# A change to a kernel

A Trainium2 kernel in raw Bass. Each change is traced through the code before it is run; then its result is given, and at the end why.

## The inputs

From the reference program:

~~~python
D_MODEL = 1024
BATCH = 1
SEQ = 512
DEPTH = 2
N_A_LAYERS = DEPTH // 2
N_B_LAYERS = DEPTH - N_A_LAYERS
D_FF = 2816
RMS_EPS = 1e-6
RWKV_HEAD_DIM = 64
RWKV_HEADS = D_MODEL // RWKV_HEAD_DIM
D_DECAY_LORA = 64
D_AAA_LORA = 64
D_MV_LORA = 32
D_GATE_LORA = 64
GN_EPS = 64e-5
DIL_GROUPS = ((128, 1), (512, 4), (2048, 16))
N_GROUPS = len(DIL_GROUPS)
ATTN_HEAD_DIM = 64
ATTN_HEADS = D_MODEL // ATTN_HEAD_DIM
Q_WIDTH = N_GROUPS * ATTN_HEADS * ATTN_HEAD_DIM
NEG_INF = -1e30
kernel_name = "rwkv7_yoco_dilated_macaron"
_drawn_inputs = setup_inputs
def setup_inputs(seed: int = 0) -> dict:
    key = jax.random.key(seed)
    ks = iter(jax.random.split(key, 40))
    f32 = jnp.float32
    D, F, NA, NB = D_MODEL, D_FF, N_A_LAYERS, N_B_LAYERS
    H, N = RWKV_HEADS, RWKV_HEAD_DIM
    def nrm(shape, scale):
        return jax.random.normal(next(ks), shape, f32) * scale
    def gain(shape):
        return 1.0 + nrm(shape, 0.02)
    def unif(shape, lo, hi):
        return jax.random.uniform(next(ks), shape, f32, lo, hi)
    return {
        "x": nrm((BATCH, SEQ, D), 1.0),
        "ffn_norm": gain((DEPTH, 2, D)),
        "ffn_w_in": nrm((DEPTH, 2, D, 2 * F), D ** -0.5),
        "ffn_w_out": nrm((DEPTH, 2, F, D), F ** -0.5),
        "mix_norm": gain((DEPTH, D)),
        "rwkv_mu": unif((NA, 6, D), 0.0, 1.0),
        "rwkv_w_rkv": nrm((NA, 3, D, D), D ** -0.5),
        "rwkv_w0": unif((NA, D), -5.0, -1.0),
        "rwkv_w1": nrm((NA, D, D_DECAY_LORA), D ** -0.5),
        "rwkv_w2": nrm((NA, D_DECAY_LORA, D), 0.1 * D_DECAY_LORA ** -0.5),
        "rwkv_a0": nrm((NA, D), 0.1),
        "rwkv_a1": nrm((NA, D, D_AAA_LORA), D ** -0.5),
        "rwkv_a2": nrm((NA, D_AAA_LORA, D), 0.5 * D_AAA_LORA ** -0.5),
        "rwkv_v0": 1.0 + nrm((NA - 1, D), 0.1),
        "rwkv_v1": nrm((NA - 1, D, D_MV_LORA), D ** -0.5),
        "rwkv_v2": nrm((NA - 1, D_MV_LORA, D), 0.5 * D_MV_LORA ** -0.5),
        "rwkv_g1": nrm((NA, D, D_GATE_LORA), D ** -0.5),
        "rwkv_g2": nrm((NA, D_GATE_LORA, D), D_GATE_LORA ** -0.5),
        "rwkv_k_k": 0.85 + nrm((NA, D), 0.05),
        "rwkv_k_a": 1.0 + nrm((NA, D), 0.05),
        "rwkv_r_k": nrm((NA, H, N), 0.1),
        "rwkv_ln_w": gain((NA, D)),
        "rwkv_ln_b": nrm((NA, D), 0.02),
        "rwkv_w_o": nrm((NA, D, D), D ** -0.5),
        "kv_norm": gain((D,)),
        "w_kv": nrm((D, 2 * Q_WIDTH), D ** -0.5),
        "k_norm": gain((N_GROUPS, ATTN_HEAD_DIM)),
        "attn_w_q": nrm((NB, D, Q_WIDTH), D ** -0.5),
        "q_norm": gain((NB, N_GROUPS, ATTN_HEAD_DIM)),
        "attn_w_o": nrm((NB, ATTN_HEADS * ATTN_HEAD_DIM, D), (ATTN_HEADS * ATTN_HEAD_DIM) ** -0.5),
    }
def setup_inputs(seed=0):
    import zlib
    import numpy as np
    out = dict(_drawn_inputs(seed))
    spreads = {}
    factors = {'ffn_norm': 3.323,
     'mix_norm': 2.884,
     'rwkv_w1': 8.0,
     'rwkv_w2': 8.0,
     'rwkv_k_k': 3.06,
     'rwkv_ln_w': 5.329,
     'rwkv_ln_b': 5.223,
     'kv_norm': 8.0,
     'k_norm': 8.0,
     'q_norm': 8.0}
    for name, (base, spread) in spreads.items():
        noise = np.random.default_rng([zlib.crc32(name.encode()), seed]).standard_normal(out[name].shape)
        drawn = base * np.exp(spread * noise) if base else spread * noise
        out[name] = __import__('jax').numpy.asarray(drawn.astype(out[name].dtype))
    for name, factor in factors.items():
        out[name] = (out[name] * factor).astype(out[name].dtype)
    return out
~~~

## The kernel

This version passes the check below. Parts that the changes do not touch are left out, as marked.

~~~python
from contextlib import ExitStack
import numpy as np
import concourse.bass as bass
from concourse import mybir
F32 = mybir.dt.float32
F32R = mybir.dt.float32r
ALU = mybir.AluOpType
ACT = mybir.ActivationFunctionType
AX = mybir.AxisListType
BF16 = mybir.dt.bfloat16
NEG = -1e30
P = 128
SLOTS = 4
LEAD = SLOTS - 1
CHUNK = 1024
# ... lines 16 to 33 left out
def rwkv_steps(pairs, chunks):
    order = []
    for entry in ORDER.split():
        place, n = entry.split(".")
        at = max(place.find("+"), place.find("-"))
# ... lines 39 to 49 left out
    last = max(steps.index(("s", pairs - 1, chunks - 1)), steps.index(("gp", pairs - 2, 0)),
               steps.index(("ytp", pairs - 2, 0)))
# ... lines 52 to 56 left out
def build(nc, a, out, lo=0, upto=99):
    x_in = a["x"]
    _, T, D = x_in.shape
    KT = D // P
    FF = a["ffn_w_out"].shape[2]
    FT = FF // P
    TB = T // P
    EPS = 1e-6
    GROUPS = FT // 2
    G_CHUNKS = KT // 2
    FFN_CHUNKS = GROUPS * G_CHUNKS + FT
    assert T == 512 and D == 1024 and FT % 2 == 0 and GROUPS % 2 == 1 and (FT - 2) % SLOTS == 0
    ctx = ExitStack()
    with ctx:
        def sb(name, shape, dt=F32):
            return ctx.enter_context(nc.sbuf_tensor(name, shape, dt))
        def sem(name):
            return ctx.enter_context(nc.semaphore(name))
        GN_EPS = 64e-5
        psum = ctx.enter_context(nc.psum_tensor("bank", [P, 8, 512], F32))
        bank = [psum[:, i, :] for i in range(8)]
        def tensors(stack, **shapes):
            return [stack.enter_context(nc.sbuf_tensor(n, [P, *sh], dt)) for n, (sh, dt) in shapes.items()]
        CH, HD = 64, 64
        NC, UNITS = T // CH, 2 * TB
        K_SQ_AT = 3 * KT * P + 32 + KT * (T + 1) + 12 * T
        C2_GAP = K_SQ_AT - 2 * NC * 2 * CH - (5 * T + 4 * NC * (CH + 1) + 5 * CH + 40 + 4 * NC + 2 * NC * CH + T
                                              + NC * CH + 2 * NC * 2 * CH + KT * CH)
        x, w_hi, ident, ones, par, stat, umask, lmask, ident2, head_ind = tensors(
            ctx, x=((KT, T), F32), w_hi=((SLOTS, CHUNK), F32R), ident=((P,), F32), ones=((P,), F32),
            par=((256,), F32), stat=((4, 16), F32), umask=((2, P), F32), lmask=((LEVELS, CH), F32), ident2=((CH,), F32),
            head_ind=((KT, 2 * KT), F32))
        (w_raw,) = tensors(ctx, w_raw=((SLOTS, CHUNK), F32))
        with ExitStack() as c:
# ... lines 91 to 103 stand in the diff
            with ExitStack() as c1:
                lora_wa, lora_g, _, h, mixed, mix_hi, mix_lo, k_sq = tensors(
                    c1, lora_wa=((2, KT, P), F32), lora_g=((KT, P), F32), c1_gap=((32,), F32), h=((KT, T + 1), F32), mixed=((4, T), F32),
                    mix_hi=((4, T), F32R), mix_lo=((4, T), F32R), k_sq=((KT, T), F32))
            with ExitStack() as c2:
                (tw, ta, dec, undec, resets, pcum, yt, ysq, ys, state, decayed, zs, cst, bs, units_k, ktok, inv_u, ln_w, bv,
                 _, ar, sel, ucum, kk, tk, pend) = tensors(
                    c2, tw=((T,), F32), ta=((T,), F32), dec=((NC, CH + 1), F32), undec=((NC, CH + 1), F32),
# ... lines 112 to 122 left out
        NG = a["k_norm"].shape[0]
        HEADS = D // HD
        with ExitStack() as c:
# ... lines 126 to 133 left out
            with ExitStack() as c4:
                stage, raw, raw_sq, group_stat = tensors(
# ... lines 136 to 145 left out
        k_dram = nc.dram_tensor("k_dram", (NG, KT, P, T), F32, kind="Internal").ap()
        v_dram = nc.dram_tensor("v_dram", (NG, TB, P, D), F32, kind="Internal").ap()
        PAR = {}
# ... lines 149 to 163 left out
        for i, (name, _) in enumerate(vectors):
            PAR[name] = i * KT
        ROWS_A = P // KT
        def col(name, k):
            return par[:, PAR[name] + k:PAR[name] + k + 1]
# ... lines 169 to 196 left out
        S = {name: sem(f"rwkv_{name}") for name in EVENTS}
# ... lines 198 to 207 left out
        w_landed = [[sem(f"w_landed{i}_{h}") for h in range(2)] for i in range(SLOTS)]
        w_hi_ready = sem("w_hi_ready")
        w_lo_ready = sem("w_lo_ready")
        w_used = sem("w_used")
# ... lines 212 to 223 left out
        rstd_step = sem("rstd_step")
        squares_spread = sem("squares_spread")
        gate_scaled = sem("gate_scaled")
# ... lines 227 to 232 stand in the diff
        y_turned = sem("y_turned")
        y_ready = sem("y_ready")
# ... lines 235 to 250 stand in the diff
        def plus(const, i, step):
            return const if i is None else i * step + const
        def load_chunk(sp, c, halves, i=None, step=0):
            s = c % SLOTS
            if i is not None or c >= SLOTS:
                sp.wait_ge(w_lo_ready, plus(c - SLOTS + 1, i, step))
            for h, (src, place) in enumerate(halves):
                sp.dma_start(place(w_raw[:, s, :]), src).then_inc(w_landed[s][h], 16)
        def row_halves(src):
            return [(src[:, h * 512:(h + 1) * 512], lambda slot, h=h: slot[:, h * 512:(h + 1) * 512])
                    for h in range(2)]
        def column_halves(srcs):
            return [(src, lambda slot, h=h: slot.rearrange("p (kt n) -> p kt n", kt=2)[:, :, h * 256:(h + 1) * 256])
                    for h, src in enumerate(srcs)]
        def split_hi(act, c, i=None, step=0):
            s = c % SLOTS
            for h in range(2):
                act.wait_ge(w_landed[s][h], plus((c // SLOTS + 1) * 16, i, step * 16 // SLOTS))
            if i is not None or c >= SLOTS:
                act.wait_ge(w_used, plus(c - SLOTS + 1, i, step))
            act.activation(w_hi[:, s, :], w_raw[:, s, :], ACT.Copy).then_inc(w_hi_ready, 1)
        def split_lo(pool, c, i=None, step=0):
            s = c % SLOTS
            pool.wait_ge(w_hi_ready, plus(c + 1, i, step))
            pool.tensor_tensor(w_lo[:, s, :], w_raw[:, s, :], w_hi[:, s, :].bitcast(F32),
                               ALU.subtract).then_inc(w_lo_ready, 1)
        def split_hi_run(act, c, n):
            if n >= 2 * SLOTS:
                with act.Fori(0, n // SLOTS) as i:
                    for u in range(SLOTS):
                        split_hi(act, c + u, i, SLOTS)
                c, n = c + n // SLOTS * SLOTS, n % SLOTS
            for u in range(n):
                split_hi(act, c + u)
        def split_lo_run(pool, c, n):
            if n >= 2 * SLOTS:
                with pool.Fori(0, n // SLOTS) as i:
                    for u in range(SLOTS):
                        split_lo(pool, c + u, i, SLOTS)
                c, n = c + n // SLOTS * SLOTS, n % SLOTS
            for u in range(n):
                split_lo(pool, c + u)
        def products(pe, o, s, w0, x_hi, x_lo, start, stop):
            hi, lo = w_hi[:, s, w0:w0 + P], w_lo[:, s, w0:w0 + P]
            pe.matmul(o, hi, x_hi, start=start, stop=False)
            pe.matmul(o, hi, x_lo, start=False, stop=False)
            return pe.matmul(o, lo, x_hi, start=False, stop=stop)
        def products_turned(pe, o, s, w0, x_hi, x_lo, start, stop):
            hi, lo = w_hi[:, s, w0:w0 + 512], w_lo[:, s, w0:w0 + 512]
# ... lines 300 to 325 left out
                dve.scalar_tensor_tensor(xg_lo[:, m], x[:, m], col(ph["gain"], m), xg_hi[:, m].bitcast(F32),
                                         ALU.mult, ALU.subtract).then_inc(xg_lo_ready, 1)
# ... lines 328 to 355 left out
        def update_act(act, ph, first=0, end=KT):
# ... lines 357 to 372 left out
        def mean_square_pe(pe, ph, b):
# ... lines 374 to 376 left out
            ts = slice(b * P, (b + 1) * P) if b < TB else slice(b - TB, T, TB)
# ... lines 378 to 380 left out
        def spread_squares_pe(pe, ph):
# ... lines 382 to 385 left out
            pe.matmul(bank[7][:, :], ones[:, :], ssq[:, :], start=True, stop=True).then_inc(squares_spread, 1)
        def rstd_dve(dve, ph):
# ... lines 388 to 391 left out
            dve.tensor_scalar(rstd[:, :], bank[7][:, :], 1.0 / D, EPS, ALU.mult, ALU.add).then_inc(rstd_step, 1)
            dve.wait_ge(rstd_step, 2 * n + 1)
            dve.reciprocal(rstd[:, :], rstd[:, :]).then_inc(rstd_step, 1)
        def rstd_act(act, ph):
            act.wait_ge(rstd_step, 2 * (ph["rstd"] + 1))
            act.activation(rstd[:, :], rstd[:, :], ACT.Sqrt).then_inc(rstd_ready, 1)
# ... lines 398 to 402 left out
        def columns_dve(dve, ph):
# ... lines 404 to 406 left out
            dve.tensor_scalar(stat[:, 0, 0:n], bank[7][:, 0:n], 1.0 / D, EPS,
                              ALU.mult, ALU.add).then_inc(var_ready, 1)
            dve.wait_ge(var_ready, st + 1)
            dve.reciprocal(stat[:, 1, 0:n], stat[:, 0, 0:n]).then_inc(inv_ready, 1)
            if ph is not mix0:
                return
            dve.wait_ge(root_ready, st + 1)
            for b in range(TB):
                dve.tensor_scalar(diag[:, b], ident[:, :], stat[:, 2, b:b + 1], None,
                                  ALU.mult).then_inc(diag_ready, 1)
        def columns_act(act, ph):
# ... lines 418 to 525 stand in the diff
                            pe.wait_ge(xg_lo_ready, KT * ph["prep"] + place(ph, k) + 1)
                        for m in range(4):
                            if first and k == 0:
                                pe.wait_ge(x_new, KT * ph["x"] + place(ph, m) + 1)
                            if half == 1 and k == 0 and m == 3:
                                pe.wait_ge(rstd_step, 2 * ph["rstd"] + 1)
                            last = products(pe, bank[4 * half + m][:, :], s, kk * 512 + m * P,
                                            xg_hi[:, k], xg_lo[:, k], k == 0, k == KT - 1)
# ... lines 534 to 570 stand in the diff
            load_chunks(range(1))
            for first, n, v in PAR_LOADS:
                sp.dma_start(par_rows[first % P:first % P + n * KT, first // P, :],
                             v.rearrange("(k p) -> k p", p=P)).then_inc(par_landed, 16)
            for i, v in enumerate((a["k_norm"], a["q_norm"][0])):
                row = PAR_QK - P + i * NG
                for half in range(2):
                    sp.dma_start(par_rows[row:row + NG, 1, half * HD:(half + 1) * HD], v).then_inc(par_landed, 16)
            load_chunks(range(1, G_CHUNKS))
# ... lines 580 to 598 left out
        def start_act(act):
# ... lines 600 to 602 left out
            act.activation(par[:, 0:P], bank[0][:, 0:P], ACT.Copy).then_inc(par_ready, 1)
            act.activation(par[:, P:P + rows_b], bank[1][:, 0:rows_b], ACT.Copy).then_inc(par_ready, 1)
            act.wait_ge(par_ready, 2)
        HD = 64
        PAIRS_H = D // P
        CH = 64
        NC = T // CH
# ... lines 610 to 613 left out
        RING = 4
# ... lines 615 to 954 left out
        LEVEL_BANK = 3
# ... lines 956 to 1199 left out
            done(dve.tensor_tensor(x_even, x_even, level_columns(l, psum[:, LEVEL_BANK:LEVEL_BANK + 2, 0:P]), ALU.add), "xs")
# ... lines 1201 to 1397 left out
            read_work(dve.tensor_tensor(ys[:, :], ys[:, :], work_bank(q, "gate")[:, :], ALU.mult), q, "gate")
# ... lines 1399 to 1523 left out
        COLS = 512
        HALVES = D // COLS
# ... lines 1526 to 1533 left out
        KV_GROUPS = [(kind, g, hf) for gs in ((0,), tuple(range(1, NG))) for kind in "kv" for g in gs for hf in range(HALVES)]
# ... lines 1535 to 1582 left out
                dve.scalar_tensor_tensor(regrouped(xg_lo[:, k]), strided(x[:, k]), col(ph["gain"], k),
                                         regrouped(xg_hi[:, k].bitcast(F32)), ALU.mult, ALU.subtract).then_inc(xg_lo_ready, 1)
# ... lines 1585 to 1754 left out
        UNITS_A = [(q, f, half) for q in range(PAIRS_H) for f in range(2) for half in range(2)]
# ... lines 1756 to 1772 left out
        def attn_consts_dve(dve):
# ... lines 1774 to 1782 left out
            chain(dve.tensor_tensor(masks_f[:, 2].rearrange("p (j r) -> p j r", r=TB),
                                    masks_f[:, 0].rearrange("p (j r) -> p j r", r=TB),
                                    penalty[:, :].unsqueeze(1).to_broadcast([P, P // TB, TB]), ALU.add))
            chain(dve.tensor_copy(ident_bf[:, :], ident[:, :]))
            causal, band, dilated = range(3)
            for i, parts in enumerate([(None, causal, band, causal), (band, causal, band, causal),
                                       (causal, dilated) * 2, (causal, dilated) * 2]):
                for j, part in enumerate(parts):
                    dst = masks_bf[:, i, j * P:(j + 1) * P]
                    chain(dve.memset(dst, NEG) if part is None else dve.tensor_copy(dst, masks_f[:, part]))
# ... lines 1793 to 1799 stand in the diff
                load_wo(sp, ph, j)
            sp.wait_ge(w_used, ph["c0"] + len(Q_GROUPS) * QKV_CHUNKS)
            for q in range(PAIRS_H):
                if q >= 2:
                    sp.wait_ge(pv_done, 4 * (q - 1))
# ... lines 1805 to 1811 stand in the diff
            k, first = j % SLOTS * 2, 0 if j >= SLOTS else COLS
            load_chunk(sp, ph["c0"] + len(Q_GROUPS) * QKV_CHUNKS + j, [
                (a["attn_w_o"][0, (k + kk) * P:(k + kk + 1) * P, first:first + COLS],
                 lambda slot, kk=kk: slot[:, kk * COLS:(kk + 1) * COLS]) for kk in range(2)])
        def score_bank(i, hh):
            return bank[2 * (i % 2) + hh]
# ... lines 1818 to 1825 stand in the diff
                pe.matmul(score_bank(i, hh)[:, :], ident_bf[:, :], masks_bf[:, 2 * f + half], start=True, stop=False)
            for b in (2 * half, 2 * half + 1):
                blk = slice(b * P, (b + 1) * P)
# ... lines 1829 to 1832 left out
                for g, (k0, k1) in parts:
                    at = (b % 2) * 256 + (P if g == 2 or f == 0 and b == 0 else 0)
                    for hh in range(2):
                        rows = slice(hh * HD, (hh + 1) * HD)
# ... lines 1837 to 1839 left out
                        if b % 2 == 1 and g != 1:
                            last.then_inc(scores_done, 1)
        def turn_pe(pe, i):
            for hh in range(2):
                if i >= 1:
                    pe.wait_ge(turn_read[hh], i)
                pe.wait_ge(p_ready, 4 * i + 2 * hh + 2)
# ... lines 1847 to 1850 left out
        def pv_pe(pe, i):
            q, f, half = UNITS_A[i]
            if half == 0:
                if q >= 1:
# ... lines 1855 to 1862 stand in the diff
                b = 2 * half + e
                for kb in range(2):
                    if f == 0 and b == 0 and kb == 0:
                        continue
                    for hh in range(2):
                        cols = slice(hh * HD, (hh + 1) * HD)
# ... lines 1869 to 1871 left out
            last.then_inc(pv_done, 1)
        def spread_weights_pe(pe, q):
            pe.wait_ge(spread_source, 2 * (q + 1))
            if q == 1:
                pe.wait_ge(picked_done, 2 * TB)
            if q >= 2:
                pe.wait_ge(weighted, 3 * (q - 2) + 2)
# ... lines 1879 to 1882 left out
            last.then_inc(w_spread, 1)
        BATCHES = ((0, HEADS - 2, 0, 7), (HEADS - 2, HEADS, 2 * HEADS - 4, 3))
        def convert_pe(pe, n):
# ... lines 1886 to 1889 left out
            last.then_inc(converted, 1)
        def pick_dve(dve, n):
            h0, h1, at, to = BATCHES[n]
            cols = 2 * (h1 - h0)
            dve.wait_ge(converted, n + 1)
# ... lines 1895 to 1898 left out
        def differences_dve(dve, n):
            h0, h1, at, _ = BATCHES[n]
# ... lines 1901 to 1913 left out
        def weights_dve(dve, n):
            h0, h1, at, _ = BATCHES[n]
# ... lines 1916 to 2119 left out
        c, u, p, st, ssqs, cols, rstds, outs, ffns, before = 0, 0, 0, 0, 0, 0, 0, 0, 0, None
        for ph in plan:
# ... lines 2122 to 2152 left out
        CHUNKS = c
# ... lines 2154 to 2200 left out
_INS = ["x", "ffn_norm", "ffn_w_in", "ffn_w_out", "mix_norm", "rwkv_mu", "rwkv_w_rkv", "rwkv_w0", "rwkv_w1",
        "rwkv_w2", "rwkv_a0", "rwkv_a1", "rwkv_a2", "rwkv_g1", "rwkv_g2", "rwkv_k_k", "rwkv_k_a", "rwkv_r_k",
        "rwkv_ln_w", "rwkv_ln_b", "rwkv_w_o", "kv_norm", "w_kv", "k_norm", "attn_w_q", "q_norm", "attn_w_o"]
# ... lines 2204 to 2210 stand in the diff
        args[name] = nc.dram_tensor(f"in_{name}", arrays[f"in_{name}"].shape, F32, kind="ExternalInput").ap()
    out = nc.dram_tensor("out_x", inputs["x"].shape, F32, kind="ExternalOutput").ap()
    build(nc, args, out)
    return run_bass_kernel_spmd(nc, [arrays], core_ids=[0]).results[0]["out_x"]
~~~

## The check

Each version is built for the chip and then run in the instruction-level simulator with its race detector on. The run must end, and the outputs must be finite and agree with the reference within bounds. A version can fail by a data race, a semaphore race, a deadlock, NaN or inf, wrong values, a read of memory that it has not written, or a refusal by the build. The simulator fills memory that was never written with NaN and refuses most reads of bytes that still belong to an earlier tile.

## Change 1, to the kernel above

~~~diff
--- before.py
+++ after.py
@@ -91,13 +91,27 @@
             units_b, inv_g, _, bk, inv_x = tensors(
                 c, units_b=((2, NC, 3 * CH), F32), inv_g=((T // 2,), F32), units_gap=((3 * T // 2,), F32),
                 bk=((2, NC, 2, CH), F32), inv_x=((T,), F32))
-        w_lo, square, ssq, rstd, diag = tensors(
-            ctx, w_lo=((SLOTS, CHUNK), F32R), square=((2, T), F32), ssq=((T,), F32), rstd=((T,), F32),
-            diag=((TB, P), F32))
+        (w_lo,) = tensors(ctx, w_lo=((SLOTS, CHUNK), F32R))
         with ExitStack() as c:
-            xg_hi, xg_lo, hid_hi, hid_lo, gate, up = tensors(
-                c, xg_hi=((KT, T), F32R), xg_lo=((KT, T), F32R), hid_hi=((FT, T), F32R), hid_lo=((FT, T), F32R),
-                gate=((2, T), F32), up=((2, T), F32))
+            (hid_first,) = tensors(c, hid_first=((2, 2, T), F32R))
+        square, ssq, diag, rstd = tensors(
+            ctx, square=((2, T), F32), ssq=((T,), F32), diag=((TB, P), F32), rstd=((T,), F32))
+        HT, KP = T // 2, KT // 2
+        with ExitStack() as c:
+            with ExitStack() as c1:
+                xg_hi, xg_lo = tensors(c1, xg_hi=((KT, T), F32R), xg_lo=((KT, T), F32R))
+            (hid,) = tensors(c, hid=((FT, T), F32))
+            with ExitStack() as c1:
+                xa, xs = tensors(c1, xa=((KP, 2, T), F32), xs=((3, KP, HT), F32))
+            with ExitStack() as c1:
+                (hid_hl,) = tensors(c1, hid_hl=((2, SLOTS, T), F32R))
+            xa_lo, xs_lo, xa_hi, xs_hi = tensors(
+                c, xa_lo=((KP, 2, T), F32R), xs_lo=((3, KP, HT), F32R), xa_hi=((KP, 2, T), F32R), xs_hi=((3, KP, HT), F32R))
+            with ExitStack() as c1:
+                (wt,) = tensors(c1, wt=((SLOTS, 3, 2, P), F32))
+            wt_lo, wt_hi, gate, up, part = tensors(
+                c, wt_lo=((SLOTS, 3, 2, P), F32R), wt_hi=((SLOTS, 3, 2, P), F32R), gate=((2, T), F32), up=((2, T), F32),
+                part=((3, HT), F32))
         with ExitStack() as c:
             x_rows, par_rows = tensors(c, x_rows=((TB, D), F32), par_rows=((2, P), F32))
         with ExitStack() as c:
@@ -227,6 +241,8 @@
         up_scaled = sem("up_scaled")
         silu_done = sem("silu_done")
         hid_done = sem("hid_done")
+        wt_step, wt_ready, wt_last_ready, sums_step, normed_hi_ready, normed_lo_ready = [sem(n) for n in (
+            "wt_step", "wt_ready", "wt_last_ready", "sums_step", "normed_hi_ready", "normed_lo_ready")]
         hid_hi_ready = sem("hid_hi_ready")
         hid_lo_ready = sem("hid_lo_ready")
         out_done = sem("out_done")
@@ -235,16 +251,16 @@
         y_right_ready = sem("y_right_ready")
         y_stored = sem("y_stored")
         stored = [sem(f"stored{i}") for i in range(2)]
-        keys_landed = [[sem(f"keys_landed{i}_{g}") for g in range(3)] for i in range(2)]
-        values_landed = [[sem(f"values_landed{i}_{g}") for g in range(3)] for i in range(2)]
+        keys_landed = [sem(f"keys_landed{i}") for i in range(2)]
+        values_landed = [[sem(f"values_landed{i}_{f}") for f in range(2)] for i in range(2)]
         (staged_even, staged_odd, v_even, v_odd, group_normed, group_turned, group_squared, group_summed,
          group_inv, group_var, group_root, gains_ready, attn_mask_step, attn_const, negmax_ready,
-         scores_done, p_ready, pv_done, converted, merged, exps_ready, weights_ready,
+         scores_done, p_ready, pv_done, converted, merged, exps_ready,
          w_spread, weighted, o_hi_ready, o_lo_ready, spread_source, picked_done) = [sem(n) for n in (
              "staged_even", "staged_odd", "v_even", "v_odd", "group_normed", "group_turned",
              "group_squared", "group_summed", "group_inv", "group_var", "group_root", "gains_ready", "attn_mask_step",
              "attn_const", "negmax_ready", "scores_done", "p_ready", "pv_done", "converted", "merged",
-             "exps_ready", "weights_ready", "w_spread", "weighted", "o_hi_ready", "o_lo_ready", "spread_source", "picked_done")]
+             "exps_ready", "w_spread", "weighted", "o_hi_ready", "o_lo_ready", "spread_source", "picked_done")]
         u_copied = [sem(f"u_copied{f}") for f in range(2)]
         turn_done = [sem(f"turn_done{i}") for i in range(2)]
         turn_read = [sem(f"turn_read{i}") for i in range(2)]
@@ -418,108 +434,287 @@
             n = columns(ph)
             act.wait_ge(inv_ready, ph["cols"] + 1)
             act.activation(stat[:, 2, 0:n], stat[:, 1, 0:n], ACT.Sqrt).then_inc(root_ready, 1)
-        PAIRS = GROUPS // 2
         IN_ORDER = tuple(range(KT))
-        STEP = 2 * G_CHUNKS
-        def peeled(ph):
-            return int(ph["nth"] == 0)
+        PLAIN = 2
+        TILES = FT - 2 * PLAIN
+        WT_CHUNKS = 2 * TILES
+        AHEAD = 6
+        NORMED_STEPS = KT + 4
+        SUMS_STEPS = NORMED_STEPS + 3 * TILES
+        def hid_at(f):
+            return f - AHEAD if f >= AHEAD else f + FT - AHEAD
+        def seven_start(ph):
+            return ph["c0"] + PLAIN * G_CHUNKS
+        def out_start(ph):
+            return seven_start(ph) + WT_CHUNKS
         def ffn_load(sp, ph):
             n, c0 = ph["n"], ph["c0"]
             w_in = a["ffn_w_in"][n // 2, n % 2].rearrange("(kt p) (h n) -> p kt h n", p=P, h=2)
             w_out = a["ffn_w_out"][n // 2, n % 2]
-            def group(c, g, i=None, js=range(G_CHUNKS)):
+            def group(g, js=range(G_CHUNKS)):
                 for j in js:
-                    load_chunk(sp, c + j, column_halves([
-                        w_in[:, 2 * j:2 * j + 2, h, bass.ds(g * 256, 256)] for h in range(2)]), i, STEP)
+                    load_chunk(sp, c0 + g * G_CHUNKS + j, column_halves([
+                        w_in[:, 2 * j:2 * j + 2, h, g * 256:(g + 1) * 256] for h in range(2)]))
             if c0 == 0:
-                start_load(sp, lambda js: group(0, 0, js=js))
+                start_load(sp, lambda js: group(0, js=js))
             if c0 > 0:
-                group(c0, 0)
+                group(0)
             if ph["update"] is None:
                 for gi in range(len(KV_GROUPS) - 2, len(KV_GROUPS)):
                     store_group(sp, plan[KV_PHASE - lo], gi)
-            with sp.Fori(0, PAIRS) as i:
+            for g in range(1, PLAIN):
+                group(g)
+            cs, c1 = seven_start(ph), out_start(ph)
+            with sp.Fori(0, TILES // 2) as i:
                 for u in range(2):
-                    group(c0 + G_CHUNKS * (u + 1), i * 2 + (u + 1), i)
-            c1 = c0 + GROUPS * G_CHUNKS
-            load_chunk(sp, c1, row_halves(w_out[0:P, :]))
-            with sp.Fori(0, (FT - 2) // SLOTS) as i:
+                    for j in range(2):
+                        load_chunk(sp, cs + 2 * u + j, [
+                            (w_in[:, 4 * j:4 * j + 4, h, bass.ds((i * 2 + (u + 2 * PLAIN)) * P, P)],
+                             lambda slot, h=h: slot.rearrange("p (kt g n) -> p kt g n", kt=4, g=2)[:, :, h, :])
+                            for h in range(2)], i, SLOTS)
+            for k in range(SLOTS):
+                load_chunk(sp, c1 + k, row_halves(w_out[(k + AHEAD) * P:(k + AHEAD + 1) * P, :]))
+            with sp.Fori(0, 3) as i:
                 for u in range(SLOTS):
-                    load_chunk(sp, c1 + 1 + u, row_halves(w_out[bass.ds(i * (SLOTS * P) + (1 + u) * P, P), :]), i, SLOTS)
-            load_chunk(sp, c1 + FT - 1, row_halves(w_out[(FT - 1) * P:FT * P, :]))
+                    load_chunk(sp, c1 + SLOTS + u, row_halves(
+                        w_out[bass.ds(i * (SLOTS * P) + (SLOTS + AHEAD + u) * P, P), :]), i, SLOTS)
+            for k in range(4 * SLOTS, FT):
+                f = (k + AHEAD) % FT
+                load_chunk(sp, c1 + k, row_halves(w_out[f * P:(f + 1) * P, :]))
+        def weight_blocks(s):
+            raw = w_raw[:, s, :].rearrange("p (a b g n) -> p a b g n", a=2, b=2, g=2)
+            return raw[:, :, 0, 0, :], raw[:, :, 0, 1, :], raw[:, :, 1, 0, :], raw[:, :, 1, 1, :]
+        def weight_sums(dve, ph, q, i=None):
+            c, at = seven_start(ph) + q, ph["nth"] * WT_CHUNKS + q
+            s = c % SLOTS
+            for h in range(2):
+                dve.wait_ge(w_landed[s][h], plus((c // SLOTS + 1) * 16, i, 16))
+            dve.wait_ge(w_used, plus(c - SLOTS + 1, i, SLOTS))
+            b11, b12, b21, b22 = weight_blocks(s)
+            t1, t2, t4 = (wt[:, s, n] for n in range(3))
+            dve.tensor_tensor(t1, b12, b11, ALU.subtract).then_inc(wt_step, 1)
+            dve.wait_ge(wt_step, plus(2 * at + 1, i, 2 * SLOTS))
+            dve.tensor_tensor(t2, b22, t1, ALU.subtract).then_inc(wt_step, 1)
+            dve.tensor_tensor(b12, b22, b12, ALU.subtract)
+            dve.wait_ge(wt_step, plus(2 * at + 2, i, 2 * SLOTS))
+            dve.tensor_tensor(t4, b21, t2, ALU.subtract).then_inc(wt_ready, 1)
+        def weight_last_lo(dve, ph, q, i=None):
+            c = seven_start(ph) + q
+            s = c % SLOTS
+            dve.wait_ge(w_hi_ready, plus(c + 1, i, SLOTS))
+            dve.tensor_tensor(wt_lo[:, s, 2], wt[:, s, 2], wt_hi[:, s, 2].bitcast(F32), ALU.subtract).then_inc(wt_last_ready, 1)
+        def weight_his(act, ph, q, i=None):
+            c, at = seven_start(ph) + q, ph["nth"] * WT_CHUNKS + q
+            s = c % SLOTS
+            act.wait_ge(wt_ready, plus(at + 1, i, SLOTS))
+            act.wait_ge(w_used, plus(c - SLOTS + 1, i, SLOTS))
+            act.activation(wt_hi[:, s], wt[:, s], ACT.Copy)
+            act.activation(w_hi[:, s, :], w_raw[:, s, :], ACT.Copy).then_inc(w_hi_ready, 1)
+        def weight_los(pool, ph, q, i=None):
+            c = seven_start(ph) + q
+            s = c % SLOTS
+            pool.wait_ge(w_hi_ready, plus(c + 1, i, SLOTS))
+            pool.tensor_tensor(wt_lo[:, s, 0:2], wt[:, s, 0:2], wt_hi[:, s, 0:2].bitcast(F32), ALU.subtract)
+            split_lo(pool, c, i, SLOTS)
+        def normed_dve(dve, ph):
+            for k in range(KT):
+                dve.scalar_tensor_tensor(xa[:, k // 2, k % 2], x[:, k], col(ph["gain"], k), rstd[:, :],
+                                         ALU.mult, ALU.mult).then_inc(sums_step, 1)
+            first, second = slice(0, HT), slice(HT, T)
+            a11, a12, a21, a22 = xa[:, :, 0, first], xa[:, :, 1, first], xa[:, :, 0, second], xa[:, :, 1, second]
+            s1, s2, s4 = (xs[:, n] for n in range(3))
+            at = SUMS_STEPS * ph["nth"] + KT
+            dve.wait_ge(sums_step, at)
+            dve.tensor_tensor(s1, a21, a22, ALU.add).then_inc(sums_step, 1)
+            dve.tensor_tensor(a21, a11, a21, ALU.subtract).then_inc(sums_step, 1)
+            dve.wait_ge(sums_step, at + 1)
+            dve.tensor_tensor(s2, s1, a11, ALU.subtract).then_inc(sums_step, 1)
+            dve.wait_ge(sums_step, at + 3)
+            dve.tensor_tensor(s4, a12, s2, ALU.subtract).then_inc(sums_step, 1)
+        def normed_halves(t):
+            return [t[:, 2 * h:2 * h + 2, e] for e in (1, 0) for h in range(2)]
+        def normed_his(act, ph, part_of):
+            places = list(zip(normed_halves(xa_hi), normed_halves(xa))) + [(xs_hi[:, n], xs[:, n]) for n in range(3)]
+            act.wait_ge(sums_step, SUMS_STEPS * ph["nth"] + NORMED_STEPS)
+            for dst, src in places[part_of]:
+                act.activation(dst, src, ACT.Copy).then_inc(normed_hi_ready, 1)
+        def normed_lo_dve(dve, ph):
+            for n, (dst, src, hi) in enumerate(zip(normed_halves(xa_lo), normed_halves(xa), normed_halves(xa_hi))):
+                dve.wait_ge(normed_hi_ready, 7 * ph["nth"] + n + 1)
+                dve.tensor_tensor(dst, src, hi.bitcast(F32), ALU.subtract).then_inc(normed_lo_ready, 1)
+        def normed_lo_pool(pool, ph):
+            pool.wait_ge(sums_step, SUMS_STEPS * ph["nth"] + NORMED_STEPS)
+            for n in range(3):
+                pool.wait_ge(normed_hi_ready, 7 * ph["nth"] + 5 + n)
+                pool.tensor_tensor(xs_lo[:, n], xs[:, n], xs_hi[:, n].bitcast(F32), ALU.subtract).then_inc(normed_lo_ready, 1)
+        def hid_slot(k):
+            return (hid_first[:, 0, k], hid_first[:, 1, k]) if k < 2 else (hid_hl[:, 0, (k - 2) % SLOTS], hid_hl[:, 1, (k - 2) % SLOTS])
+        def hid_source(k, i=None):
+            return hid[:, k] if i is None else hid[:, bass.ds(plus(k, i, SLOTS), 1), :].rearrange("p a t -> p (a t)")
+        def hid_high(act, ph, k, i=None):
+            base, c1 = ph["nth"] * FT, out_start(ph)
+            act.wait_ge(hid_done, base + min(k + AHEAD + 1, FT) if k < AHEAD else base + FT)
+            if k >= 2:
+                act.wait_ge(w_used, plus(c1 + max(k - SLOTS + 1, 0) if k >= AHEAD else c1, i, SLOTS))
+            act.activation(hid_slot(k)[0], hid_source(k, i), ACT.Copy).then_inc(hid_hi_ready, 1)
+        def hid_low(dve, ph, k, i=None):
+            base = ph["nth"] * FT
+            hi, low = hid_slot(k)
+            dve.wait_ge(hid_hi_ready, plus(base + k + 1, i, SLOTS))
+            dve.tensor_tensor(low, hid_source(k, i), hi.bitcast(F32), ALU.subtract).then_inc(hid_lo_ready, 1)
         def ffn_act(act, ph):
-            n, c0 = ph["n"], ph["c0"]
-            base = ph["nth"] * FT
-            def silus(t, i=None):
-                for f in range(2):
-                    act.wait_ge(gate_scaled, plus(base + t + f + 1, i, 4))
-                    act.activation(gate[:, f], gate[:, f], ACT.Silu).then_inc(silu_done, 1)
-                for f in range(2):
-                    act.wait_ge(hid_done, plus(base + t + f + 1, i, 4))
-                    act.activation(hid_hi[:, bass.ds(plus(t + f, i, 4), 1), :], up[:, f:f + 1, :],
-                                   ACT.Copy).then_inc(hid_hi_ready, 1)
+            c0, base = ph["c0"], ph["nth"] * FT
+            c1 = out_start(ph)
+            def silu(t, i=None):
+                act.wait_ge(gate_scaled, plus(base + t + 1, i, 2))
+                act.activation(gate[:, t % 2], gate[:, t % 2], ACT.Silu).then_inc(silu_done, 1)
+            def step(n, i=None):
+                if 2 * n + 5 < WT_CHUNKS:
+                    weight_his(act, ph, 2 * n + 5, i)
+                else:
+                    split_hi(act, c1 + 2 * n + 5 - WT_CHUNKS)
+                if n < 0:
+                    for t in range(2 * PLAIN - 2, 2 * PLAIN):
+                        silu(t)
+                else:
+                    silu(2 * PLAIN + n, i)
+                if 2 * n + 6 < WT_CHUNKS:
+                    weight_his(act, ph, 2 * n + 6, i)
+                elif 2 * n + 6 - WT_CHUNKS < SLOTS:
+                    split_hi(act, c1 + 2 * n + 6 - WT_CHUNKS)
             if ph["update"] is None:
                 for i in range(2):
                     act.wait_ge(stored[i], 16 * (len(KV_GROUPS) // 2))
-            def two_groups(i=None):
+            for j in range(SLOTS, 2 * SLOTS - 1):
+                split_hi(act, c0 + j)
+            normed_his(act, ph, slice(0, 4))
+            split_hi(act, c0 + 2 * SLOTS - 1)
+            for t in range(2):
+                silu(t)
+            normed_his(act, ph, slice(4, 7))
+            for q in range(3):
+                weight_his(act, ph, q)
+            for n in range(-1, 2):
+                step(n)
+            with act.Fori(0, 6) as i:
                 for u in range(2):
-                    for j in range(G_CHUNKS):
-                        split_hi(act, c0 + SLOTS + G_CHUNKS * u + j, i, STEP)
-                    silus(2 * u, i)
-            if peeled(ph):
-                two_groups()
-            with act.Fori(peeled(ph), PAIRS) as i:
-                two_groups(i)
-            for j in range(G_CHUNKS - 1):
-                split_hi(act, c0 + SLOTS + STEP * PAIRS + j)
-            silus(FT - 2)
-            c1 = c0 + LEAD + GROUPS * G_CHUNKS
-            split_hi_run(act, c1, min(FT, CHUNKS - c1))
+                    step(2 + u, i)
+            for n in range(14, TILES):
+                step(n)
+                if n >= TILES - 2:
+                    hid_high(act, ph, n - TILES + 2)
+            hid_high(act, ph, 2)
+            hid_high(act, ph, 3)
+            for j in range(SLOTS, AHEAD):
+                split_hi(act, c1 + j)
+                hid_high(act, ph, j)
+            with act.Fori(0, 3) as i:
+                for u in range(SLOTS):
+                    split_hi(act, c1 + AHEAD + u, i, SLOTS)
+                    hid_high(act, ph, AHEAD + u, i)
+            for j in range(AHEAD + 3 * SLOTS, FT + LEAD):
+                if c1 + j < CHUNKS:
+                    split_hi(act, c1 + j)
+                if j < FT:
+                    hid_high(act, ph, j)
         def ffn_dve(dve, ph):
-            n, c0 = ph["n"], ph["c0"]
-            base = ph["nth"] * FT
-            def evacuate(t, half, i=None):
-                dve.wait_ge(w_used, plus(c0 + G_CHUNKS * (t // 2 + 1), i, STEP))
+            c0, base = ph["c0"], ph["nth"] * FT
+            cs = seven_start(ph)
+            def times(t, f, dst, i=None):
+                dve.wait_ge(silu_done, plus(base + t + 1, i, 2))
+                dve.wait_ge(up_scaled, plus(base + t + 1, i, 2))
+                dve.tensor_tensor(dst, gate[:, f], up[:, f], ALU.mult).then_inc(hid_done, 1)
+            def plain(g):
+                dve.wait_ge(w_used, c0 + G_CHUNKS * (g + 1))
                 for f in range(2):
-                    dve.tensor_tensor(gate[:, f], bank[4 * half + f][:, :], rstd[:, :],
-                                      ALU.mult).then_inc(gate_scaled, 1)
+                    dve.tensor_tensor(gate[:, f], bank[4 * (g % 2) + f][:, :], rstd[:, :], ALU.mult).then_inc(gate_scaled, 1)
                 for f in range(2):
-                    if i is not None or base + t > 0:
-                        dve.wait_ge(hid_lo_ready, plus(base + t, i, 4))
-                    dve.tensor_tensor(up[:, f], bank[4 * half + 2 + f][:, :], rstd[:, :],
-                                      ALU.mult).then_inc(up_scaled, 1)
+                    dve.tensor_tensor(up[:, f], bank[4 * (g % 2) + 2 + f][:, :], rstd[:, :], ALU.mult).then_inc(up_scaled, 1)
                 for f in range(2):
-                    dve.wait_ge(silu_done, plus(base + t + f + 1, i, 4))
-                    dve.wait_ge(up_scaled, plus(base + t + f + 1, i, 4))
-                    dve.tensor_tensor(up[:, f], gate[:, f], up[:, f], ALU.mult).then_inc(hid_done, 1)
-                for f in range(2):
-                    dve.wait_ge(hid_hi_ready, plus(base + t + f + 1, i, 4))
-                    tile = bass.ds(plus(t + f, i, 4), 1)
-                    dve.tensor_tensor(hid_lo[:, tile, :], up[:, f:f + 1, :], hid_hi[:, tile, :].bitcast(F32),
-                                      ALU.subtract).then_inc(hid_lo_ready, 1)
+                    times(2 * g + f, f, hid[:, hid_at(2 * g + f)])
+            def seven(n, i=None):
+                b, f, t = 4 * (n % 2), n % 2, 2 * PLAIN + n
+                at = SUMS_STEPS * ph["nth"] + NORMED_STEPS + 3 * n
+                first, second = slice(0, HT), slice(HT, T)
+                p1, p2, p3, p4, p5, p6, p7 = [bank[b + k // 2][:, k % 2 * HT:(k % 2 + 1) * HT] for k in range(7)]
+                dve.wait_ge(w_used, plus(cs + 2 * n + 2, i, SLOTS))
+                dve.tensor_copy(part[:, 2], p1).then_inc(sums_step, 1)
+                dve.wait_ge(sums_step, plus(at + 1, i, 6))
+                dve.tensor_tensor(part[:, 0], p6, part[:, 2], ALU.add).then_inc(sums_step, 1)
+                dve.tensor_tensor(gate[:, f, first], p2, part[:, 2], ALU.add)
+                dve.wait_ge(sums_step, plus(at + 2, i, 6))
+                dve.tensor_tensor(part[:, 1], p7, part[:, 0], ALU.add).then_inc(sums_step, 1)
+                dve.tensor_tensor(up[:, f, first], p5, part[:, 0], ALU.add)
+                dve.wait_ge(sums_step, plus(at + 3, i, 6))
+                dve.tensor_tensor(gate[:, f, second], p4, part[:, 1], ALU.add).then_inc(gate_scaled, 1)
+                dve.tensor_tensor(up[:, f, second], p5, part[:, 1], ALU.add)
+                dve.tensor_tensor(up[:, f, first], p3, up[:, f, first], ALU.add).then_inc(up_scaled, 1)
+                if i is None:
+                    times(t, f, hid[:, hid_at(t)])
+                else:
+                    times(t, f, hid[:, bass.ds(plus(t - AHEAD, i, 2), 1), :].rearrange("p a t -> p (a t)"), i)
+            def step(n, i=None):
+                if 2 * n + 5 < WT_CHUNKS:
+                    weight_sums(dve, ph, 2 * n + 5, i)
+                if 2 * n + 4 < WT_CHUNKS:
+                    weight_last_lo(dve, ph, 2 * n + 4, i)
+                if n < 0:
+                    plain(PLAIN - 1)
+                else:
+                    seven(n, i)
+                if 2 * n + 6 < WT_CHUNKS:
+                    weight_sums(dve, ph, 2 * n + 6, i)
+                if 2 * n + 5 < WT_CHUNKS:
+                    weight_last_lo(dve, ph, 2 * n + 5, i)
             dve.wait_ge(rstd_ready, ph["rstd"] + ph["copied"] + 1)
-            if peeled(ph):
+            if ph["update"] is None:
+                for i in range(2):
+                    dve.wait_ge(stored[i], 16 * (len(KV_GROUPS) // 2))
+            normed_dve(dve, ph)
+            plain(0)
+            weight_sums(dve, ph, 0)
+            normed_lo_dve(dve, ph)
+            weight_last_lo(dve, ph, 0)
+            weight_sums(dve, ph, 1)
+            weight_sums(dve, ph, 2)
+            weight_last_lo(dve, ph, 1)
+            for n in range(-1, 2):
+                step(n)
+            with dve.Fori(0, 6) as i:
                 for u in range(2):
-                    evacuate(2 * u, u)
-            with dve.Fori(peeled(ph), PAIRS) as i:
-                for u in range(2):
-                    evacuate(2 * u, u, i)
-            evacuate(FT - 2, 0)
+                    step(2 + u, i)
+            for n in range(14, TILES):
+                step(n)
+                if n >= TILES - 2:
+                    hid_low(dve, ph, n - TILES + 2)
+            for k in range(2, AHEAD):
+                hid_low(dve, ph, k)
+            with dve.Fori(0, 3) as i:
+                for u in range(SLOTS):
+                    hid_low(dve, ph, AHEAD + u, i)
+            for k in range(AHEAD + 3 * SLOTS, FT):
+                hid_low(dve, ph, k)
         def ffn_pool(pool, ph):
-            c = ph["c0"] + LEAD
-            split_lo_run(pool, c, min(FFN_CHUNKS, CHUNKS - c))
+            for c in range(ph["c0"] + LEAD, seven_start(ph)):
+                split_lo(pool, c)
+            normed_lo_pool(pool, ph)
+            with pool.Fori(0, WT_CHUNKS // SLOTS) as i:
+                for q in range(SLOTS):
+                    weight_los(pool, ph, q, i)
+            c1 = out_start(ph)
+            split_lo_run(pool, c1, min(FT + LEAD, CHUNKS - c1))
         def ffn_pe(pe, ph):
-            n, c0 = ph["n"], ph["c0"]
-            base = ph["nth"] * FT
+            c0, base = ph["c0"], ph["nth"] * FT
+            cs, c1 = seven_start(ph), out_start(ph)
             if ph["update"] is None:
                 pe.wait_ge(v_even, 2 * (KEYS_GROUPS - 1))
                 pe.wait_ge(v_odd, 2 * (KEYS_GROUPS - 1))
-            def group(c, g, half, i=None, first=False):
+            def group(c, g, half, first=False):
                 for j in range(G_CHUNKS):
                     s = (c + j) % SLOTS
-                    pe.wait_ge(w_lo_ready, plus(c + j + 1, i, STEP))
-                    if j == 0 and g > 0 and (i is not None or base + g > 1):
-                        pe.wait_ge(up_scaled, plus(base + 2 * (g - 1), i, 4))
+                    pe.wait_ge(w_lo_ready, c + j + 1)
+                    if j == 0 and g > 0 and base + g > 1:
+                        pe.wait_ge(up_scaled, base + 2 * (g - 1))
                     for kk in range(2):
                         k = 2 * j + kk
                         if first:
@@ -534,37 +729,62 @@
                         if first and ph["stat"] is not None and j == 2 and kk == 0:
                             spread_squares_pe(pe, ph)
                     last.then_inc(w_used, 1)
+            def seven(n, i=None):
+                b = 4 * (n % 2)
+                first, second = slice(0, HT), slice(HT, T)
+                for j in range(2):
+                    c, at = cs + 2 * n + j, ph["nth"] * WT_CHUNKS + 2 * n + j
+                    s = c % SLOTS
+                    pe.wait_ge(w_lo_ready, plus(c + 1, i, SLOTS))
+                    pe.wait_ge(wt_last_ready, plus(at + 1, i, SLOTS))
+                    if j == 0:
+                        if n == 0:
+                            pe.wait_ge(normed_lo_ready, 7 * (ph["nth"] + 1))
+                        pe.wait_ge(up_scaled, base + 2 if n == 0 else plus(base + n + 3, i, 2))
+                    for e in range(2):
+                        k = 2 * j + e
+                        plain_w = [(w_hi[:, s, w0:w0 + P], w_lo[:, s, w0:w0 + P]) for w0 in
+                                   (e * 512, e * 512 + 256, e * 512 + 384, e * 512 + P)]
+                        b11, b21, b22, t3 = plain_w
+                        t1, t2, t4 = [(wt_hi[:, s, w, e], wt_lo[:, s, w, e]) for w in range(3)]
+                        s1, s2, s4 = [(xs_hi[:, w, k], xs_lo[:, w, k]) for w in range(3)]
+                        a11, a12, s3, a22 = [(xa_hi[:, k, o, ts], xa_lo[:, k, o, ts]) for ts in (first, second) for o in range(2)]
+                        for m, ((hi, lo), (x_hi, x_lo)) in enumerate((
+                                (b11, a11), (b21, a12), (b22, s4), (t4, a22), (t1, s1), (t2, s2), (t3, s3))):
+                            o = bank[b + m // 2][:, m % 2 * HT:(m % 2 + 1) * HT]
+                            pe.matmul(o, hi, x_hi, start=k == 0 and m % 2 == 0, stop=False, skip_group_check=True)
+                            pe.matmul(o, hi, x_lo, start=False, stop=False, skip_group_check=True)
+                            last = pe.matmul(o, lo, x_hi, start=False, stop=k == KP - 1, skip_group_check=True)
+                    last.then_inc(w_used, 1)
             group(c0, 0, 0, first=True)
             if ph["update"] is None:
                 pe.wait_ge(v_even, 2 * KEYS_GROUPS)
                 pe.wait_ge(v_odd, 2 * KEYS_GROUPS)
-            if peeled(ph):
+            group(c0 + G_CHUNKS, 1, 1)
+            for n in range(2):
+                seven(n)
+            with pe.Fori(0, TILES // 2 - 1) as i:
                 for u in range(2):
-                    group(c0 + G_CHUNKS * (u + 1), u + 1, 1 - u)
-            with pe.Fori(peeled(ph), PAIRS) as i:
-                for u in range(2):
-                    group(c0 + G_CHUNKS * (u + 1), u + 1, 1 - u, i)
-            c1 = c0 + GROUPS * G_CHUNKS
-            def rows(c, k, order, start=False, stop=False, i=None):
-                s = c % SLOTS
+                    seven(2 + u, i)
+            def rows(k, start=False, stop=False, i=None):
+                c = c1 + k
                 pe.wait_ge(w_lo_ready, plus(c + 1, i, SLOTS))
-                tile = bass.ds(plus(k, i, SLOTS), 1)
-                for m in order:
-                    if start:
-                        pe.wait_ge(up_scaled, base + FT - (2 if m >= 4 else 0))
-                        pe.wait_ge(hid_lo_ready, base + FT - 2)
-                    last = products(pe, bank[m][:, :], s, m * P, hid_hi[:, tile, :], hid_lo[:, tile, :],
-                                    start, stop)
+                pe.wait_ge(hid_lo_ready, plus(base + k + 1, i, SLOTS))
+                hi, low = hid_slot(k)
+                for m in range(KT):
+                    if start and m % 4 == 0:
+                        pe.wait_ge(up_scaled, base + FT - (0 if m >= 4 else 1))
+                    last = products(pe, bank[m][:, :], c % SLOTS, m * P, hi, low, start, stop)
                     if stop and m < KT - 1:
                         last.then_inc(out_done, 1)
                 last.then_inc(w_used, 1)
-            rows(c1, 0, [4, 5, 6, 7, 0, 1, 2, 3], start=True)
-            with pe.Fori(0, (FT - 2) // SLOTS) as i:
+            for k in range(AHEAD):
+                rows(k, start=k == 0)
+            with pe.Fori(0, 3) as i:
                 for u in range(SLOTS):
-                    if u == SLOTS - 1:
-                        pe.wait_ge(hid_lo_ready, base + FT)
-                    rows(c1 + 1 + u, 1 + u, range(KT), i=i)
-            rows(c1 + FT - 1, FT - 1, range(KT), stop=True)
+                    rows(AHEAD + u, i=i)
+            for k in range(AHEAD + 3 * SLOTS, FT):
+                rows(k, stop=k == FT - 1)
         def start_load(sp, load_chunks):
             for b in range(TB):
                 sp.dma_start(x_rows[:, b, :], x_in[0, b * P:(b + 1) * P, :]).then_inc(x_landed[b], 16)
@@ -1793,7 +2013,7 @@
         ATTN_CONSTS = 4 + 16
         def load_keys(sp, q):
             for g in range(NG):
-                sp.dma_start(keys[:, q % 2, g], k_dram[g, q]).then_inc(keys_landed[q % 2][g], 16)
+                sp.dma_start(keys[:, q % 2, g], k_dram[g, q]).then_inc(keys_landed[q % 2], 16)
         def attn_load(sp, ph):
             qkv_load(sp, ph)
             for j in range(SLOTS):
@@ -1805,7 +2025,7 @@
                     load_keys(sp, q)
                 for g in range(NG):
                     sp.dma_start(values[:, q % 2, g], v_dram[g, :, :, q * P:(q + 1) * P].rearrange("b p n -> p b n")
-                                 ).then_inc(values_landed[q % 2][g], 16)
+                                 ).then_inc(values_landed[q % 2][min(g, 1)], 16)
             for j in range(SLOTS, KT):
                 load_wo(sp, ph, j)
         def load_wo(sp, ph, j):
@@ -1818,8 +2038,7 @@
         def scores_pe(pe, i):
             q, f, half = UNITS_A[i]
             if f == 0 and half == 0:
-                for g in range(NG):
-                    pe.wait_ge(keys_landed[q % 2][g], 16 * (q // 2 + 1))
+                pe.wait_ge(keys_landed[q % 2], 16 * NG * (q // 2 + 1))
             for hh in range(2):
                 if i >= 2:
                     pe.wait_ge(p_ready, 4 * (i - 2) + 2 * hh + 2)
@@ -1855,8 +2074,7 @@
                     pe.wait_ge(u_copied[f], q)
                 if i == NU - 2:
                     pe.wait_ge(picked_done, TB)
-                for g in ([0] if f == 0 else [1, 2]):
-                    pe.wait_ge(values_landed[q % 2][g], 16 * (q // 2 + 1))
+                pe.wait_ge(values_landed[q % 2][f], 16 * (1 if f == 0 else 2) * (q // 2 + 1))
             for hh in range(2):
                 pe.wait_ge(turn_read[hh], i + 1)
             for e in range(2):
@@ -2204,7 +2422,7 @@
 def kernel(**inputs):
     import concourse.bacc as bacc
     from concourse.bass_utils import run_bass_kernel_spmd
-    nc = bacc.Bacc("TRN2", target_bir_lowering=False, num_devices=1)
+    nc = bacc.Bacc("TRN2", target_bir_lowering=False, num_devices=1, dynamic_dma_scratch_size=8192)
     arrays, args = {}, {}
     for name in _INS:
         arrays[f"in_{name}"] = np.ascontiguousarray(inputs[name])
~~~

### Trace

1. Hunks in order.
 - Allocation: `hid_first` over `square`, `ssq`, `diag`; `rstd` moved last; one fp32 `hid`; new `xa/xs`, `hid_hl`, `wt`, their hi/lo, `part`.
 - Semaphores: six added; `keys_landed` cut from 6 to 2, `values_landed` from 6 to 4, `weights_ready` dropped.
 - FFN: two plain groups, then 18 tiles by seven half-width products (banks `b` to `b+3`), then 22 output chunks.
 - Attention: keys counted on one semaphore per slot, values of groups 1 and 2 together.
 - `dynamic_dma_scratch_size=8192`.

2. Space, in bytes. Permanent: x, w_hi, w_raw, w_lo 65536; ident, ones, par, stat, umask, ident2, head_ind 4096; lmask 256·LEVELS; square, ssq, diag, rstd 10240. FFN: hid 45056; xa/xs lo and hi 57344; wt lo and hi 24576; gate and up 8192; part 3072; together 138240. The sum is 218112 + 256·LEVELS. The Trainium skill gives 224 KiB active less the descriptor scratch; with 8192 for scratch, about 221,000 remain. LEVELS up to 11 fits. Its line is left out; the old FFN layout, 210944 + 256·LEVELS against about 212,800, already caps it at 7.

3. Do the overlays line up? `xa` and `xs` (16384 + 12288) sit exactly under `xa_lo` and `xs_lo`, so the low parts are written in place. `wt` sits under `wt_lo` likewise. `hid_hl` (16384) covers `xa_lo`; its writer waits for `w_used` at `c1`, after every seven-product. `xg` covers hid positions 0–15; plain tiles 0–3 go to positions 16–19 and n=0,1 to 20,21. Position 0 is written at n=2, when group 1 is finished. These hold.

4. `bk` (8192) now lies over square, ssq and diag, and `inv_x` over rstd. Their writers are left out. `hid_first` is overwritten by the next `square` only after output, and PE reads it at k=0,1, before `out_done`.

5. Chunk totals: 8 + 36 + 22 = 66, equal to `FFN_CHUNKS`. ACT takes c0+4..c0+7, 36 weight chunks, then c1..c1+24; Pool takes c0+3..c0+7, 36, then 25. The ends agree.

6. Algebra. With even/odd k tiles and time halves, t1=b12−b11, t2=b22−t1, t3=b22−b12, t4=b21−t2; s1=a21+a22, s2=s1−a11, s3=a11−a21, s4=a12−s2. Gate first = p1+p2; U2=p1+p6; U3=U2+p7; gate second = U3+p4; up first = U2+p5+p3; up second = U3+p5. The signs are right. Each VectorE instruction has one PSUM input.

7. PSUM flags: `start=k == 0 and m % 2 == 0` clears the bank; the odd m writes the other 256 columns, whose bits are then clear, so it overwrites and afterwards accumulates. The skill's PSUM page allows this for disjoint columns.

8. Bank reuse. n=0 waits `up_scaled` base+2 (plain 0 drained), n=1 base+4, n=2 base+5, n=17 base+20, the count after seven(15). Rows wait base+21 for banks 0–3 and base+22 for 4–7. All match.

9. Deadlock? First trips: DVE `weight_sums(3)` needs `w_used` cs (group 1). `weight_sums(4)` needs cs+1, so seven(0) j=0, which needs `wt_last_ready` 1, already given. `weight_sums(6)` needs cs+3, seven(1) j=0, with `weight_last_lo(2)` done in step −1. Middle, n=2 at i=3 stands for n=8: chunks 21 and 22, all sums advance 4 chunks per trip. Last: ACT n=15 does his(35), split c1; n=16 c1+1, c1+2; n=17 c1+3 needs `w_used` c1, and DVE delivered `weight_last_lo(35)` at n=15. No cycle appears.

10. Weight slot: b12 is replaced in `w_raw` after t1 completed (`wt_step` 2·at+1). `wt_ready` stands on the later t4, ACT reads next, Pool after `w_hi_ready`, and the reload waits for `w_lo_ready`. The cross-engine chain is there, with the strict FIFO of VectorE behind the uncounted t3.

11. Output rows: position k holds f=(k+6)%22, the loads use the same mapping, `hid_done` base+k+7 matches, and slot reuse waits for c1+k−3.

12. Keys: 48 per round in one slot. The next load of the slot comes behind `pv_done` of all units of pair q−2, so counts do not mix. Values: 16 and 32 per round agree with `min(g, 1)`. Any use of `weights_ready` would be in left-out lines.

13. VectorE's own dependencies in `seven`. part[2] is read after at+1, part[0] after at+2, part[1] after at+3. What of `up[:, f, first]`? The order is: part[1] with the increment to at+3; `tensor_tensor(up[:, f, first], p5, part[:, 0], ALU.add)` with no increment; `wait_ge(sums_step, at+3)`; gate second; up second; then `tensor_tensor(up[:, f, first], p3, up[:, f, first], ALU.add)`. The wait is met by part[1], which was issued before the first write of up. No later wait precedes the read.

14. Does program order suffice? The skill's VectorE page says the DRAIN does not make a same-engine read-after-write safe and a semaphore is wanted. It also measured that one intervening op removes the stale read, and two intervene here, so the values may well be right. A detector working from semaphores has nothing for this pair. The surrounding code waits even with one op between: part[0]→part[1], s1→s2, t2→t4, and DVE's own `up_scaled` before `times`.

15. Weighing: arithmetic, counts, space and slots hold. The one unordered pair is the two-step up first half, met in seven(0) of the first FFN and on every tile. The forecast is a data race there; the alternative is a pass, if the detector accepts two intervening VectorE instructions as order.

Verdict before the run: it fails with a data race (chance of passing: 45 in 100).

### Result

The version failed with a data race.

~~~text
RaceCondition: Single-core race (core 0)
READ(up) without proper synchronization with prior op WRITE(up) which is DVE instruction #88, but this READ is only synchronized with DVE instructions through #87.
Prior Instruction I-5770 : DVE TensorTensor out=[dt.float32@up_set:[[1024, 128], [1, 256]]] in=[dt.float32@bank_set+1024:[[4096, 128], [1, 256]], dt.float32@part_set:[[768, 128], [1, 256]]] op=AluOpType.add 
Current Instruction I-5774 : DVE TensorTensor out=[dt.float32@up_set:[[1024, 128], [1, 256]]] in=[dt.float32@bank_set+512:[[4096, 128], [1, 256]], dt.float32@up_set:[[1024, 128], [1, 256]]] op=AluOpType.add  update:S[up_scaled]++1
~~~

## Trying a fix

Step 13 found this fault. Instruction #88 (I-5770) is the first write of `up[:, f, first]`; #87 is `part[:, 1]`, whose increment meets `at + 3`; the reader is I-5774. Issuing #88 ahead of `part[:, 1]` lets that existing wait cover it without new counts.

~~~diff
--- before.py
+++ after.py
@@ -644,6 +644,6 @@
                 dve.tensor_tensor(gate[:, f, first], p2, part[:, 2], ALU.add)
                 dve.wait_ge(sums_step, plus(at + 2, i, 6))
+                dve.tensor_tensor(up[:, f, first], p5, part[:, 0], ALU.add)
                 dve.tensor_tensor(part[:, 1], p7, part[:, 0], ALU.add).then_inc(sums_step, 1)
-                dve.tensor_tensor(up[:, f, first], p5, part[:, 0], ALU.add)
                 dve.wait_ge(sums_step, plus(at + 3, i, 6))
                 dve.tensor_tensor(gate[:, f, second], p4, part[:, 1], ALU.add).then_inc(gate_scaled, 1)
~~~

Both swapped instructions read only `part[:, 0]` and their own bank columns, after `at + 2`. The wait for `at + 3` now follows the completion of `part[:, 1]`, and with it the earlier `up` write in the same in-order queue. Counts, space and values stay unchanged. The remaining risk is a second fault that this early stop in the first FFN hid, in the later tiles, the output rows, the attention or left-out overlay writers. Chance of passing: 77 in 100.

The patched version passed the check.

The run confirms that the swap cures the pair: the wait at `at + 3` now covers the `up` write, with every count unchanged. It adds no wait and gives up no part of the change; only `part[:, 1]` is issued one instruction later. No second fault showed, in the first FFN or after it. The patched version was not run on a chip. The printed code shows no other place to mend.

## Why change 1 failed

The deciding rule is the checker's, read from its message: a same-engine read-after-write on VectorE needs an explicit drain or a wait that covers the write, such as a wait on a count that the write, or a compute instruction after it on that engine, supplies. The VectorE page agrees that the DRAIN is no such fence.

Before the change each `up[:, f]` was formed by one multiply and read only after its own `up_scaled` count.

On a chip (not run) harm is not expected: that page measured one intervening DVE op removing the stale read, and two stand here. There the message is stricter than the measurement.

The trace in hindsight. The forecast was right, and for the real cause: step 13 found the exact pair.

Step 11 is false as a general count: "`hid_done` base+k+7 matches" holds only for k below 6; from k = 6 the code waits `base + FT`, that is base+22. Its "slot reuse waits for c1+k−3" is right from k = 6, where reuse begins.

The result settles step 14's open doubt: two intervening instructions do not count as order for the checker. Steps 2 (LEVELS), 4 (writers of `bk`, `inv_x`) and 12 (`weights_ready`) rested on left-out lines; the patched version leaves those places unchanged and passes.

To carry over. When a VectorE sequence is split or reordered, for example into partial sums, check for each read of an earlier result that an explicit drain or some wait before the read covers the writer, as a wait does that counts the writer or a compute instruction after it on that engine, not only one issued before the writer; intervening instructions do not satisfy the checker.
